# A change to a kernel

A Trainium2 kernel in Tile. Each change is traced through the code before it is run; then its result is given, and at the end why.

## The inputs

From the reference program:

~~~python
D_MODEL = 1024
BATCH = 1
SEQ = 512
DEPTH = 2
HEAD_DIM = 64
N_Q_HEADS = 8
N_KV_HEADS = 2
GQA_GROUP = N_Q_HEADS // N_KV_HEADS
WINDOW = 128
ROPE_THETA = 10000.0
RET_HEADS = 4
RET_QK_DIM = 128
RET_V_DIM = 2 * RET_QK_DIM
RET_CHUNK = 128
RET_THETA = 10000.0
D_FF = 4 * D_MODEL
EPS = 1e-6
ATT_Q = N_Q_HEADS * HEAD_DIM
ATT_KV = N_KV_HEADS * HEAD_DIM
RET_QK = RET_HEADS * RET_QK_DIM
RET_V = RET_HEADS * RET_V_DIM
SPLIT_SIZES = (ATT_Q, ATT_KV, ATT_KV, RET_QK, RET_QK, RET_V, RET_V, D_MODEL, D_MODEL)
W_IN = sum(SPLIT_SIZES)
SPLIT_POINTS = tuple(int(v) for v in np.cumsum(SPLIT_SIZES)[:-1])
GRID_W = 64
CTX_LEN = 256
D_MIX = D_MODEL
D_MLSTM = D_MIX // 2
D_NA = D_MIX - D_MLSTM
H_MLSTM = D_MLSTM // HEAD_DIM
H_NA = D_NA // HEAD_DIM
N_GATE = 4 * H_MLSTM
D_IN = 4 * D_MLSTM + 3 * D_NA + N_GATE
MLSTM_CHUNK = 64
NA_ROWS_MAX = 8
NA_COLS = 16
D_FF_2 = 4 * D_MODEL
N_MOD = 6
ROPE_BASE = 10000.0
F_BIAS_LO = 3.0
F_BIAS_HI = 6.0
_drawn_inputs = setup_inputs
def setup_inputs(seed=0):
    out = dict(first_inputs(seed))
    for name, value in second_inputs(seed + 1).items():
        if name != "x":
            out[name + "_2"] = value
    return out
def setup_inputs(seed=0):
    import zlib
    import numpy as np
    out = dict(_drawn_inputs(seed))
    spreads = {}
    factors = {'sinks': 6.938,
     'norm1_g_2': 5.777,
     'mlstm_norm_g_2': 8.0,
     'rpb_2': 8.0,
     'norm2_g_2': 4.381,
     'final_g_2': 2.844}
    for name, (base, spread) in spreads.items():
        noise = np.random.default_rng([zlib.crc32(name.encode()), seed]).standard_normal(out[name].shape)
        drawn = base * np.exp(spread * noise) if base else spread * noise
        out[name] = jnp.asarray(drawn.astype(out[name].dtype))
    for name, factor in factors.items():
        out[name] = (out[name] * factor).astype(out[name].dtype)
    return out
~~~

## The kernel

This version passes the check below. Parts that the changes do not touch are left out, as marked.

~~~python
import itertools
import numpy as np
import concourse.bass as bass
from concourse import mybir
F32 = mybir.dt.float32
F32R = mybir.dt.float32r
AF = mybir.ActivationFunctionType
ALU = mybir.AluOpType
AX = mybir.AxisListType
PSUM = bass.MemoryType.PSUM
NEG = -1.0e30
EPS = 1e-6
T = 512
D = 1024
KT = 8
NU = 53
FF = 4096
Z_IN = 6912
def host_constants():
    c = {}
    c["c_id"] = np.eye(128, dtype=np.float32)
    pos = np.arange(T, dtype=np.float64)
# ... lines 23 to 30 left out
    ret = np.stack([np.cos(ang), np.sin(ang) * sgn[:, None]], 1)
    c["c_rot"] = np.concatenate([rope, ret], 1).astype(np.float32)
    q = np.arange(128)[:, None]
    k = np.arange(256)[None]
    rel = q + 128 - k
    c["c_band"] = np.where((rel >= 0) & (rel < 128), 0.0, NEG).astype(np.float32)
    lg = np.log(1.0 - 2.0 ** (-5.0 - np.arange(4)))
    j = np.arange(128)[:, None]
    i = np.arange(T)[None]
    d = np.where(i >= j, np.exp(lg[:, None, None] * np.maximum(i - j, 0)[None]), 0.0)
    c["c_dec"] = np.ascontiguousarray((d * 128.0 ** -0.5).transpose(1, 0, 2)).astype(np.float32)
    tok = np.arange(T)
    invf = 10000.0 ** (-np.arange(16) / 16.0)
    ang = np.concatenate([invf[:, None] * (tok // 64)[None], invf[:, None] * (tok % 64)[None]], 0)
    ang = ang[p % 32]
    sgn = np.where((p % 64) < 32, -1.0, 1.0)
    c["c_axial"] = np.stack([np.cos(ang), np.sin(ang) * sgn[:, None]], 1).astype(np.float32)
    s = np.arange(128)[:, None]
    t = np.arange(128)[None]
    c["c_tri"] = np.stack([np.where(t >= s, 0.0, NEG), np.where(t <= s, 0.0, NEG)], 1).astype(np.float32)
    rst = np.ones((64, T))
    rst[:32, 0::128] = 0.0
    rst[32:, 127::128] = 0.0
    c["c_rst"] = rst.astype(np.float32)
    sel = np.zeros((64, 8, 128))
    for pr in range(4):
        for d in range(2):
            for m in range(128):
                sel[32 * d + 2 * pr + m // 64, 2 * pr + d, m] = 1.0
    c["c_sel"] = sel.astype(np.float32)
    qc = (np.arange(128) % 16)[:, None]
    def win(lo, kc):
        return np.where((kc >= lo) & (kc <= lo + 15), 0.0, NEG)
    def patch(c0, w):
        return np.tile(np.arange(c0, c0 + w), 8)[None]
    first = np.maximum(qc, 8)
    last = np.minimum(qc, 8)
    c["c_win"] = np.concatenate([win(first, patch(16, 16)), win(first, patch(8, 8)),
                                 win(qc, patch(0, 16)), win(qc, patch(16, 16)),
                                 win(last, patch(0, 16)), win(last, patch(16, 8))], 1).astype(np.float32)
    return c
def lay_out(a):
    r = np.pad(np.asarray(a), ((0, 0), (0, 0), (0, 0), (8, 8)))
    return np.ascontiguousarray(r[:, :, ::-1, ::-1])
def woven(main, nmain, side, nside):
    j = 0
    for i, _ in enumerate(main):
        while side is not None and j * nmain < (i + 1) * nside:
            j += 1
            if next(side, StopIteration) is StopIteration:
                side = None
        yield
    if side is not None:
        yield from side
def weave(main, nmain, side, nside):
    run(woven(main, nmain, side, nside))
def run(*gens):
    for g in gens:
        for _ in g:
            pass
def staged(n, *stages):
    for i in range(n + len(stages) - 1):
        for d in reversed(range(len(stages))):
            if 0 <= i - d < n:
                stages[d](i - d)
        yield
def chain(*gens):
    for g in gens:
        yield from g
class Net:
    def __init__(self, tc, A, out):
        self.tc = tc
        self.nc = tc.nc
        self.A = A
        self.out = out
        self.n = 0
        self.marks = None
    def mark(self, label):
        if self.marks is not None:
            self.marks.append((self.nc.next_id(), label))
    def nm(self, base):
        self.n += 1
        return f"{base}_{self.n}"
    def pool(self, name, bufs=1, space=None):
        if space is None:
            return self.tc.tile_pool(name=name, bufs=bufs)
        return self.tc.tile_pool(name=name, bufs=bufs, space=space)
    def t(self, pool, shape, dt=F32, tag=None, bufs=None):
        tag = tag or self.nm("t")
        kw = {} if bufs is None else {"bufs": bufs}
        return pool.tile(shape, dt, name=self.nm(tag), tag=tag, **kw)
    def u(self, n=T, dt=F32):
        return self.t(self.up, [128, T], dt, "u")[:, :n]
    def ps(self, tag):
        return self.t(self.pp[tag], [128, 512], F32, tag)
    def packed(self, n):
        while True:
            if n == T:
                yield self.u()
            else:
                two = self.u()
                yield two[:, 0:n]
                yield two[:, n : 2 * n]
    def pair(self, n):
        if n == T:
            return self.u(T, F32R), self.u(T, F32R)
        t = self.u(T, F32R)
        return t[:, 0:n], t[:, n : 2 * n]
    def split(self, src, n=T, into=None):
        nc = self.nc
        hi, lo = into or self.pair(n)
        nc.scalar.activation(hi, src, AF.Copy)
        nc.vector.tensor_tensor(lo, src, hi.bitcast(F32), op=ALU.subtract)
        return hi, lo
    def scaled_split(self, src, g):
        nc = self.nc
        hi, lo = self.pair(T)
        nc.scalar.activation(hi, src, AF.Copy, scale=g)
        nc.vector.scalar_tensor_tensor(lo, src, g, hi.bitcast(F32), op0=ALU.mult, op1=ALU.subtract)
        return hi, lo
    def w_load(self, ap, kt, cols):
        st = self.t(self.wp, [128, 2048], F32, "wst", 2)
        v = st[:, : kt * cols].rearrange("p (k c) -> p k c", k=kt)
        self.nc.sync.dma_start(out=v, in_=ap.rearrange("(k p) c -> p k c", p=128))
        return v
    def w_split(self, v, kt, cols):
        nc = self.nc
        hi = self.t(self.wp, [128, 1024], F32R, "whi", 3)
        lo = self.t(self.wp, [128, 1024], F32R, "wlo", 3)
        h = hi[:, : kt * cols].rearrange("p (k c) -> p k c", k=kt)
        l = lo[:, : kt * cols].rearrange("p (k c) -> p k c", k=kt)
        nc.scalar.activation(h, v, AF.Copy)
        nc.vector.tensor_tensor(l, v, h.bitcast(F32), op=ALU.subtract)
        return h, l
    def w_tiles(self, ap, kt):
        C = ap.shape[1]
        per = 2048 // (kt * 128)
        for c0 in range(0, C, per * 128):
            n = min(per * 128, C - c0)
            v = self.w_load(ap[:, c0 : c0 + n], kt, n)
            for j in range(0, n, 128):
                yield self.w_split(v[:, :, j : j + 128], kt, 128)
    def mm3(self, ps, wh, wl, xh, xl, first, last):
        mm = self.nc.tensor.matmul
        mm(out=ps, lhsT=wh, rhs=xh, start=first, stop=False)
        mm(out=ps, lhsT=wh, rhs=xl, start=False, stop=False)
        mm(out=ps, lhsT=wl, rhs=xh, start=False, stop=last)
    def gemm_t(self, w, xs, n, kt, order=None):
        wh, wl = w
        ps = self.ps("g")[:, :n]
        order = list(order or range(kt))
        for k in order:
            self.mm3(ps, wh[:, k], wl[:, k], xs[k][0], xs[k][1], k == order[0], k == order[-1])
        return ps
    def products(self, ap, xs, n, kt, sink, order=None):
        for i, w in enumerate(self.w_tiles(ap, kt)):
            sink(i, self.gemm_t(w, xs, n, kt, order))
            yield
    def tok_products(self, ap, xs, nb, evac):
        cols = ap.shape[1]
        kper = 1024 // cols
# ... lines 192 to 195 left out
        mm = self.nc.tensor.matmul
        for b in range(nb):
# ... lines 198 to 206 left out
            yield
    def sq_acc(self, acc, src, first, n=T):
        nc = self.nc
        if first:
            nc.scalar.activation(acc, src, AF.Square)
        else:
            s = self.u(n)
            nc.scalar.activation(s, src, AF.Square)
            nc.vector.tensor_tensor(acc, acc, s, op=ALU.add)
    def rstd_cols(self, col, v, n):
        nc = self.nc
        sh = list(col.shape)
        m, s, y = [self.t(self.sp, [128, 16], F32, f"rs{i}", 2)[:, : sh[1]] for i in range(3)]
        nc.vector.tensor_scalar(m, v, 1.0 / n, EPS, op0=ALU.mult, op1=ALU.add)
        nc.scalar.activation(s, m, AF.Sqrt)
        nc.vector.reciprocal(s, s)
        nc.vector.tensor_tensor(y, s, s, op=ALU.mult)
        nc.vector.tensor_tensor(y, y, m, op=ALU.mult)
        nc.vector.tensor_scalar(y, y, -0.5, 1.5, op0=ALU.mult, op1=ALU.add)
        nc.vector.tensor_tensor(col, s, y, op=ALU.mult)
    def tok_sums(self, ps, accs, nb):
        mm = self.nc.tensor.matmul
        for b in range(nb):
            for i, a in enumerate(accs):
                mm(out=ps[:, b : b + 1], lhsT=a[:, b * 128 : (b + 1) * 128], rhs=self.ones[:, 0:1],
                   start=i == 0, stop=i == len(accs) - 1)
    def bcast(self, ps, col, nb):
        for b in range(nb):
            self.nc.tensor.matmul(out=ps[:, b * 128 : (b + 1) * 128],
                                  lhsT=col[:, b : b + 1].broadcast_to([128, 128]),
                                  rhs=self.ident, start=True, stop=True)
    def rms_end(self, acc, square=False, n=T):
        nc = self.nc
        nb = n // 128
# ... lines 241 to 250 left out
        row = self.u(n)
        nc.vector.tensor_copy(row, pb[:, :n])
        return col, row
    def transposes(self, srcs, n):
        for k in range(KT):
            ps = self.ps("g")
            for b in range(n // 128):
                self.nc.tensor.transpose(ps[:, b * 128 : (b + 1) * 128],
                                         srcs[b][k // 4][:, (k % 4) * 128 : (k % 4 + 1) * 128], self.ident)
            yield k, ps[:, :n]
    def load_tokens(self, ap, n):
        srcs = []
        for b in range(n // 128):
            srcs.append([self.u(), self.u()])
            for c in range(2):
                self.nc.sync.dma_start(out=srcs[b][c], in_=ap[b * 128 : (b + 1) * 128, c * T : (c + 1) * T])
        return srcs
    def get_x(self, d, n=T):
        src = self.packed(n)
        xs = []
        for k in range(KT):
            xs.append(next(src))
            self.nc.sync.dma_start(out=xs[k], in_=d[k])
        return xs
    def put_x(self, xs, d):
        for k in range(KT):
            self.nc.sync.dma_start(out=d[k], in_=xs[k])
    def swap_dma(self, dst, src, kind):
        dma = self.nc.sync.dma_start
        if kind == 0:
            for b in range(4):
                dma(out=dst[32 * b : 32 * b + 32], in_=src[32 * (b ^ 1) : 32 * (b ^ 1) + 32])
        else:
            dma(out=dst[0:128:2], in_=src[1:128:2])
            dma(out=dst[1:128:2], in_=src[0:128:2])
    def rotate(self, ps, cos, sin, kind):
        nc = self.nc
        z, zs = self.u(), self.u()
        nc.scalar.activation(z, ps, AF.Copy)
        self.swap_dma(zs, z, kind)
        nc.vector.tensor_tensor(z, z, cos, op=ALU.mult)
        nc.gpsimd.tensor_tensor(zs, zs, sin, op=ALU.mult)
        nc.vector.tensor_tensor(z, z, zs, op=ALU.add)
        return z
    def key_pairs(self, z, p0, n):
        nc = self.nc
        h2, l2 = self.pair(n)
        src = z[p0 : p0 + 64]
        nc.scalar.activation(h2[0:64], src, AF.Copy)
        nc.scalar.activation(h2[64:128], src, AF.Copy)
        same = h2[p0 : p0 + 64].bitcast(F32)
        nc.vector.tensor_tensor(l2[0:64], src, same, op=ALU.subtract)
        nc.vector.tensor_tensor(l2[64:128], src, same, op=ALU.subtract)
        return h2, l2
    def query_stack(self, z, p0, n, perm=None):
        nc = self.nc
        qs = self.u(n, F32R)
        o = 64 - p0
        src = z[p0 : p0 + 64]
        a, b = qs[p0 : p0 + 64], qs[o : o + 64]
        if perm is not None:
            src, a, b = perm(src, False), perm(a, True), perm(b, True)
        nc.scalar.activation(a, src, AF.Copy)
        nc.vector.tensor_tensor(b, src, a.bitcast(F32), op=ALU.subtract)
        return qs
    def consts(self):
        nc, A = self.nc, self.A
        cp = self.cp
        self.ident = self.t(cp, [128, 128])
        nc.sync.dma_start(out=self.ident, in_=A["c_id"])
        self.ones = self.t(cp, [128, 1])
        nc.gpsimd.memset(self.ones, 1.0)
    def attention(self, zq, zk, av, sink8, ao):
        nc = self.nc
        V = nc.vector
        mm = nc.tensor.matmul
        keys, qs, pairs, units = {}, {}, {}, {}
        def prep(p):
            if p % 2 == 0:
                keys[p // 2] = self.key_pairs(zk, 64 * (p // 2), T)
            qs[p] = [self.query_stack(zq[p], 64 * j, T) for j in range(2)]
        def scores(i):
            p, b = divmod(i, 4)
            if i == 0:
                prep(0)
            if b == 0:
                pairs[p] = [self.t(self.bp, [128, 4, 2], F32, tag, 3) for tag in ("mx", "den")]
            if b == 2 and p < 3:
                prep(p + 1)
            kh, kl = keys[p // 2]
            nb = 1 if b == 0 else 2
            nk = 128 * nb
            k0 = (b + 1 - nb) * 128
            S = self.ps("s").rearrange("p (j k) -> p j k", j=2)
            mx, den = pairs[p][:2]
            ss = self.u().rearrange("p (j k) -> p j k", j=2)
            nm = self.t(self.bp, [128, 2], F32, "nm", 3)
            for j in range(2):
                lq = qs[p][j][:, b * 128 : (b + 1) * 128]
                mm(out=S[:, j, :nk], lhsT=lq, rhs=kh[:, k0 : k0 + nk], start=True, stop=False)
                mm(out=S[:, j, :nk], lhsT=lq, rhs=kl[:, k0 : k0 + nk], start=False, stop=True)
            for j in range(2):
                V.tensor_tensor_reduce(ss[:, j, :nk], S[:, j, :nk], self.band[:, 256 - nk :], 1.0,
                                       sink8[:, 2 * p + j : 2 * p + j + 1], ALU.add, ALU.max, mx[:, b, j : j + 1])
            V.tensor_scalar(nm, mx[:, b], -0.125, None, op0=ALU.mult)
            for j in range(2):
                nc.scalar.activation(ss[:, j, :nk], ss[:, j, :nk], AF.Exp, bias=nm[:, j : j + 1], scale=0.125,
                                     accum_out=den[:, b, j : j + 1])
            units[i] = (nb, k0, ss)
        def turn(i):
            nb, k0, ss = units[i]
            pt = self.ps("t")
            for c in range(nb):
                for j in range(2):
                    nc.tensor.transpose(pt[:, (2 * c + j) * 128 : (2 * c + j + 1) * 128],
                                        ss[:, j, c * 128 : (c + 1) * 128], self.ident)
            P = self.u()
            if i % 2 == 0:
                nc.scalar.activation(P[:, : 256 * nb], pt[:, : 256 * nb], AF.Copy)
            else:
                V.tensor_copy(P[:, : 256 * nb], pt[:, : 256 * nb])
            units[i] = (nb, k0, P)
        def values(i):
            p, b = divmod(i, 4)
            nb, k0, P = units[i]
            if b == 0:
                pairs[p].append(self.na_pair())
            po = pairs[p][2]
            g = 64 * (p // 2)
            for j in range(2):
                for c in range(nb):
                    mm(out=po[:, b, j], lhsT=P[:, (2 * c + j) * 128 : (2 * c + j + 1) * 128],
                       rhs=av[:, k0 // 128 + c, g : g + 64], start=c == 0, stop=c == nb - 1)
            if b == 3:
                mx, den, _ = pairs[p]
                V.tensor_tensor(mx, sink8[:, 2 * p : 2 * p + 2].unsqueeze(1).broadcast_to([128, 4, 2]), mx, op=ALU.subtract)
                nc.scalar.activation(mx, mx, AF.Exp, scale=0.125)
                V.tensor_tensor(den, den, mx, op=ALU.add)
                pairs[p] = self.na_norm(po, den, 4)
        def finish(i):
            if i % 4 == 3:
                self.na_finish(pairs[i // 4], 4, None, ao)
# ... lines 393 to 431 left out
    def silu_gate(self, ps, row):
        nc = self.nc
        z, s = self.u(), self.u()
        nc.vector.tensor_tensor(z, ps, row, op=ALU.mult)
        nc.scalar.activation(s, z, AF.Sigmoid)
        nc.gpsimd.tensor_tensor(z, z, s, op=ALU.mult)
        return z
    def sig_gate(self, ps, row):
        nc = self.nc
        z = self.u()
        nc.vector.tensor_tensor(z, ps, row, op=ALU.mult)
        nc.scalar.activation(z, z, AF.Sigmoid)
        return z
    def mlp(self, w1, w2, xs, n, done, parts=4):
        nc = self.nc
        F = FF // parts
        for q in range(parts):
            us = []
            def up(i, ps):
                r = self.u(n)
                nc.scalar.activation(r, ps, AF.Relu)
                nc.vector.tensor_tensor(r, r, ps, op=ALU.mult)
                us.append(self.split(r, n))
            yield from self.products(w1[:, q * F : (q + 1) * F], xs, n, KT, up)
            yield from self.products(w2[q * F : (q + 1) * F, :], us, n, F // 128, lambda m, ps: done(q, m, ps))
# ... lines 457 to 487 left out
    def final_norm(self, xs, acc, hx):
        _, row = self.rms_end(acc)
        yield
        acc = self.u()
        for k in range(KT):
            self.nc.vector.scalar_tensor_tensor(xs[k], xs[k], self.gm[:, 4, k : k + 1], row, op0=ALU.mult, op1=ALU.mult)
            self.sq_acc(acc, xs[k], k == 0)
            yield
        yield from self.modulate(xs, acc, self.mods[0], 0, 0, T, hx)
        self.put_x(xs, self.xd)
# ... lines 498 to 501 left out
        col, row = self.rms_end(acc)
# ... lines 503 to 513 left out
        def projections():
            for h in range(4):
                for o in (768, 1280):
                    yield from self.products(
                        w_in[:, o + 128 * h : o + 128 * h + 128], hs, T, KT,
                        lambda i, ps: qk.append(self.split(self.rotate(ps, rot[:, 2], rot[:, 3], 1))))
                v = self.t(self.bp, [128, 4, 256], F32, "rv", 4)
                vs.append(v)
                yield from self.tok_products(
                    w_in[:, 1792 + 256 * h : 2048 + 256 * h], hs, 4,
                    lambda b, ps: nc.scalar.activation(v[:, b], ps, AF.Copy, scale=col[:, b : b + 1]))
# ... lines 525 to 529 left out
        def ret_gates(h):
            return self.products(w_in[:, 2816 + 256 * h : 3072 + 256 * h], hs, T, KT,
                                 lambda i, ps: gates.append(self.silu_gate(ps, row)))
        def mix_gates(m):
            for o in (3840, 4864):
                yield from self.products(w_in[:, o + 128 * m : o + 128 * m + 256], hs, T, KT,
                                         lambda i, ps: sg.append(self.sig_gate(ps, row)))
        def ret(h):
            return self.retention(h, qk[2 * h], qk[2 * h + 1], vs[h], lambda: gates[2 * h : 2 * h + 2], rt)
# ... lines 539 to 543 left out
        mx = []
# ... lines 545 to 565 left out
        hs = []
        def add_mix(m, ps):
            nc.vector.tensor_tensor(xs[m], xs[m], ps, op=ALU.add)
            hs.append(self.scaled_split(xs[m], gm[:, 2 + l, m : m + 1]))
            self.sq_acc(acc, xs[m], m == 0)
        run(self.products(A["w_out"][l], mx, T, KT, add_mix))
        _, r2 = self.rms_end(acc, square=True)
# ... lines 573 to 575 left out
        def done(q, m, ps):
            t = self.u()
            nc.vector.tensor_tensor(t, ps, r2, op=ALU.mult)
            nc.vector.tensor_tensor(xs[m], xs[m], t, op=ALU.add)
            if q == 3:
                if l == 0:
                    nxt.append(self.scaled_split(xs[m], gm[:, 1, m : m + 1]))
                self.sq_acc(acc2, xs[m], m == 0)
# ... lines 584 to 590 left out
    def store_x(self, xs, dst):
        nc = self.nc
        for b in range(4):
            for c in range(2):
                o = self.u()
                ps = self.ps("g")
                for k in range(4):
                    nc.tensor.transpose(ps[:, k * 128 : (k + 1) * 128], xs[4 * c + k][:, b * 128 : (b + 1) * 128], self.ident)
                nc.vector.tensor_copy(o, ps)
                nc.sync.dma_start(out=dst[b * 128 : (b + 1) * 128, c * T : (c + 1) * T], in_=o)
    def vec_cols(self):
        nc, A = self.nc, self.A
        self.vc = self.t(self.cp, [128, 2, 128])
        rows = self.u()
# ... lines 605 to 657 left out
        _, row = self.rms_end(acc, n=n)
# ... lines 659 to 680 left out
        bias = self.t(self.bp, [128, 1], F32, "gb", 2)
# ... lines 682 to 686 left out
    def gate_rows(self, ps, bias, n, m0, res):
        nc = self.nc
        nch = n // 128
        V = nc.vector
        row = lambda: self.u(n)[0:64]
# ... lines 692 to 698 left out
        nc.scalar.activation(e, e, AF.Exp, scale=-1.0)
        s = row()
        V.tensor_scalar(s, e, 2.0, None, op0=ALU.add)
        V.reciprocal(s, s)
        V.tensor_tensor(s, s, e, op=ALU.mult)
        V.tensor_tensor(e, s, s, op=ALU.mult)
# ... lines 705 to 709 left out
        V.scalar_tensor_tensor(p, p, 1.0, s, op0=ALU.add, op1=ALU.mult)
        V.tensor_scalar(fz, fz, 0.0, None, op0=ALU.min)
# ... lines 712 to 721 left out
        V.tensor_tensor_scan(m[fw], fz[fw], ig[fw], i_fw, op0=ALU.add, op1=ALU.max)
        V.tensor_tensor_scan(m[bw, ::-1], fz[bw, ::-1], ig[bw, ::-1], i_bw, op0=ALU.add, op1=ALU.max)
        V.tensor_tensor_scan(b[fw], rst[fw], fz[fw], 0.0, op0=ALU.mult, op1=ALU.add)
# ... lines 725 to 727 left out
        V.tensor_tensor(a, b, m, op=ALU.subtract)
# ... lines 729 to 745 left out
        V.tensor_tensor(g(tmp), g(a), mb(0), op=ALU.add)
# ... lines 747 to 763 left out
    def gate_cols(self, rows, n):
        nc = self.nc
        V = nc.vector
# ... lines 767 to 785 left out
    def mlstm_states(self, km, vaug, gates, C, n, st):
        nc = self.nc
        V = nc.vector
# ... lines 789 to 822 left out
    def mlstm_out(self, km, qm, vaug, gates, n, st, so, ys):
        nc = self.nc
        V = nc.vector
        dr, cols, _, _ = gates
# ... lines 827 to 830 left out
        def weights(i):
# ... lines 832 to 843 left out
            W = Ws[i] = self.u(n)
# ... lines 845 to 849 left out
        def scores(i):
            p, j, d = i // 4, i // 2 % 2, i % 2
            p0 = 64 * j
            if d == 0:
                S = Ss[i] = self.ps("s")
                for c in range(nch):
                    cs = slice(128 * c, 128 * c + 128)
                    nc.tensor.matmul(out=S[:, cs], lhsT=km[p][p0 : p0 + 64, cs], rhs=qm[p][p0 : p0 + 64, cs], start=True, stop=True)
            V.scalar_tensor_tensor(Ws[i], Ss[i - d][:, :n], 0.125, Ws[i], op0=ALU.mult, op1=ALU.mult)
        def outs(i):
            p, j, d = i // 4, i // 2 % 2, i % 2
            h, p0 = 2 * p + j, 64 * j
            W = Ws.pop(i)
# ... lines 863 to 874 left out
            H = Hs[p].rearrange("p (c j e) -> p c j e", j=2, e=64)
# ... lines 876 to 882 left out
            if i % 4 == 3:
                self.head_norm(Hs[p], p, so, n)
        def turn(i):
            if i % 4 != 3:
                return
            ps = self.ps("t")
            for c in range(nch):
                nc.tensor.transpose(ps[:, 128 * c : 128 * c + 128], Hs[i // 4][:, 128 * c : 128 * c + 128], self.ident)
            ys.append(self.split(ps[:, :n], n))
        return staged(16, weights, lambda i: None, scores, outs, lambda i: None, turn)
    def head_norm(self, H, p, so, n):
        nc = self.nc
        V = nc.vector
# ... lines 896 to 900 left out
        V.tensor_reduce(mu, hv, axis=AX.X, op=ALU.add)
        V.tensor_scalar(mu, mu, -1.0 / 64, None, op0=ALU.mult)
        V.tensor_tensor(hv, hv, wide(mu), op=ALU.add)
# ... lines 904 to 906 left out
        for c in range(nch):
            cs = slice(128 * c, 128 * c + 128)
            nc.gpsimd.tensor_tensor(H[:, cs], H[:, cs], so[c][:, 128 * p : 128 * p + 128], op=ALU.mult)
        self.rstd_cols(rs, var, 64)
        V.tensor_tensor(hv, hv, wide(rs), op=ALU.mult)
    def out_gate(self, w, hs, n, l, so):
        nc = self.nc
        mg = self.u()
        nc.sync.dma_start(out=mg, in_=self.A["mlstm_norm_g_2"][l].unsqueeze(0).broadcast_to([128, T]))
        so += [self.u() for _ in range(n // 128)]
        for c0 in range(0, T, 256):
            yield from self.tok_products(
                w[:, 1536 + c0 : 1792 + c0], hs, n // 128,
                lambda b, ps: nc.scalar.activation(so[b][:, c0 : c0 + 256], ps, AF.Sigmoid))
        for b in range(n // 128):
            nc.gpsimd.tensor_tensor(so[b], so[b], mg, op=ALU.mult)
    def proj(self, w, hs, n, res, scale=1.0):
        src = self.packed(n)
        def sink(i, ps):
            res.append(next(src))
            self.nc.scalar.activation(res[-1], ps, AF.Copy, scale=scale)
        return self.products(w, hs, n, KT, sink)
    def v_aug(self, w, hs, n, st):
        nc = self.nc
        nch = n // 128
        va = st["va"] = self.t(self.bp, [128, 4, 8, 65], F32, "va", 1)[:, :nch]
        nc.gpsimd.memset(va[:, :, :, 64:65], 1.0)
        for c0 in range(0, T, 256):
            yield from self.tok_products(
                w[:, c0 : c0 + 256], hs, nch,
                lambda b, ps: nc.scalar.activation(va[:, b, c0 // 64 : c0 // 64 + 4, 0:64],
                                                   ps.rearrange("p (h e) -> p h e", e=64), AF.Copy))
    def na_pair(self, tag="o"):
        return self.ps(tag).rearrange("p (b j e) -> p b j e", j=2, e=64)
    def na_norm(self, po, den, nb):
        V = self.nc.vector
        V.reciprocal(den[:, 0:nb], den[:, 0:nb])
        ot = self.u(128 * nb)
        V.tensor_tensor(ot.rearrange("p (b e) -> p b e", e=64), po[:, 0:nb].rearrange("p b j e -> p (b j) e"),
                        den[:, 0:nb].rearrange("p b j -> p (b j)").unsqueeze(2).broadcast_to([128, 2 * nb, 64]), op=ALU.mult)
        return ot
    def na_finish(self, ot, nb, perm, ys):
        nc = self.nc
        n = 128 * nb
        pt = self.ps("t")
        for b in range(nb):
            nc.tensor.transpose(pt[:, 128 * b : 128 * b + 128], ot[:, 128 * b : 128 * b + 128], self.ident)
        hi, lo = self.pair(n)
        src = pt[:, :n]
        a, b_, s = (hi, lo, src) if perm is None else (perm(hi, False), perm(lo, False), perm(src, True))
        nc.scalar.activation(a, s, AF.Copy)
        nc.vector.tensor_tensor(b_, s, a.bitcast(F32), op=ALU.subtract)
        ys.append((hi, lo))
    def na_ctx(self, zq, zk, vc, ys):
        nc = self.nc
        mm = nc.tensor.matmul
        heads, pairs, units = {}, {}, {}
        def prep(h):
            heads[h] = (self.key_pairs(zk[h // 2], 64 * (h % 2), 256), self.query_stack(zq[h // 2], 64 * (h % 2), 256))
        def scores(i):
            h, b = divmod(i, 2)
            if i == 0:
                prep(0)
            if b == 0 and h < 7:
                prep(h + 1)
            if i % 4 == 0:
                pairs[h // 2] = [self.t(self.bp, [128, 4, 2], F32, "nden", 3)]
            (kh, kl), qs = heads[h]
            S = self.ps("s")[:, 0:256]
            lq = qs[:, 128 * b : 128 * b + 128]
            mm(out=S, lhsT=lq, rhs=kh, start=True, stop=False)
            mm(out=S, lhsT=lq, rhs=kl, start=False, stop=True)
            mx = self.t(self.bp, [128, 2], F32, "nmx", 3)[:, 0:1]
            nc.vector.tensor_reduce(mx, S, axis=AX.X, op=ALU.max)
            nc.vector.tensor_scalar(mx, mx, -1.0, None, op0=ALU.mult)
            P = units[i] = self.u(256)
            nc.scalar.activation(P, S, AF.Exp, bias=mx, accum_out=pairs[h // 2][0][:, b, h % 2 : h % 2 + 1])
        def turn(i):
            P = units[i]
            pt = self.ps("t")
            for c in range(2):
                nc.tensor.transpose(pt[:, 128 * c : 128 * c + 128], P[:, 128 * c : 128 * c + 128], self.ident)
            PT = units[i] = self.u(256)
            nc.vector.tensor_copy(PT, pt[:, 0:256])
        def values(i):
            h, b = divmod(i, 2)
            p, j = h // 2, h % 2
            PT = units.pop(i)
            if i % 4 == 0:
                pairs[p].append(self.na_pair())
            den, po = pairs[p]
            for c in range(2):
                mm(out=po[:, b, j], lhsT=PT[:, 128 * c : 128 * c + 128], rhs=vc[c][:, 64 * h : 64 * h + 64],
                   start=c == 0, stop=c == 1)
            if i % 4 == 3:
                pairs[p] = self.na_norm(po, den, 2)
        def finish(i):
            if i % 4 == 3:
                self.na_finish(pairs[i // 4], 2, None, ys)
        return staged(16, scores, turn, values, finish)
    def bias_table(self, l, h):
        nc = self.nc
        raw = self.t(self.bp, [128, 8, 32], F32, "braw", 2)
        rp = self.A["rpb_pad"]
        for qr in range(8):
            off = rp[l, h, qr, 0:1].offset
            src = bass.AP(rp.tensor, off, [[1, 16], [47, 8], [1, 32]])
            nc.sync.dma_start(out=raw[16 * qr : 16 * qr + 16], in_=src)
        tb = self.t(self.bp, [128, 640], F32, "btab", 2)
        rv = raw[:, ::-1, ::-1]
        o = 0
        for c0, w in ((16, 16), (8, 8), (0, 16), (16, 16), (0, 16), (16, 8)):
            d = lambda ap: ap[:, o : o + 8 * w].rearrange("p (r c) -> p r c", r=8)
            nc.gpsimd.tensor_tensor(d(tb), rv[:, :, c0 : c0 + w], d(self.win), op=ALU.add)
            o += 8 * w
        return tb
    def na_x(self, l, zq, zk, V, zkc, vc, ys):
        nc = self.nc
        mm = nc.tensor.matmul
        grid = lambda ap: ap.rearrange("p (r c) -> p r c", c=64)
        def perm(ap, out):
            if out:
                return ap.rearrange("p (b r c) -> p r b c", b=4, r=8)
            return ap.rearrange("p (r b c) -> p r b c", r=8, b=4)
        blocks = [(0, [(0, 8, 16), (3, 0, 8)]), (192, [(0, 8, 16), (1, 24, 16)]),
                  (192, [(1, 24, 16), (2, 40, 16)]), (448, [(2, 40, 16), (3, 56, 8)])]
        heads, pairs, units = {}, {}, {}
        def prep(h):
            p, p0 = h // 2, 64 * (h % 2)
            heads[h] = (self.key_pairs(zk[p], p0, T), self.key_pairs(zkc[p], p0, 256),
                        self.query_stack(zq[p], p0, T, perm), self.bias_table(l, h))
        def scores(i):
            h, b = divmod(i, 4)
            o, pieces = blocks[b]
            if i == 0:
                prep(0)
            if b == 1 and h < 7:
                prep(h + 1)
            if i % 8 == 0:
                pairs[h // 2] = [self.t(self.bp, [128, 4, 2], F32, "nden", 3)]
            (kh, kl), (ch, cl), qs, tb = heads[h]
            S = self.ps("s")
            lq = qs[:, 128 * b : 128 * b + 128]
            mm(out=S[:, 0:256], lhsT=lq, rhs=ch, start=True, stop=False)
            mm(out=S[:, 0:256], lhsT=lq, rhs=cl, start=False, stop=True)
            mx = self.t(self.bp, [128, 2], F32, "nmx", 3)
            nc.vector.tensor_reduce(mx[:, 0:1], S[:, 0:256], axis=AX.X, op=ALU.max)
            c1 = 256 + 8 * sum(w for _, _, w in pieces)
            if c1 == 512:
                c0 = pieces[0][1]
                view = lambda ap: grid(ap)[:, :, c0 : c0 + 32].rearrange("p r (j c) -> p j r c", j=2)
                mm(out=S[:, 256:512], lhsT=lq, rhs=view(kh), start=True, stop=False)
                mm(out=S[:, 256:512], lhsT=lq, rhs=view(kl), start=False, stop=True)
            else:
                q0 = 256
                for (_, c0, w) in pieces:
                    out = S[:, q0 : q0 + 8 * w]
                    mm(out=out, lhsT=lq, rhs=grid(kh)[:, :, c0 : c0 + w], start=True, stop=False)
                    mm(out=out, lhsT=lq, rhs=grid(kl)[:, :, c0 : c0 + w], start=False, stop=True)
                    q0 += 8 * w
            nc.vector.tensor_tensor_reduce(S[:, 256:c1], S[:, 256:c1], tb[:, o : o + c1 - 256], 1.0, mx[:, 0:1],
                                           ALU.add, ALU.max, mx[:, 1:2])
            nc.vector.tensor_scalar(mx[:, 1:2], mx[:, 1:2], -1.0, None, op0=ALU.mult)
            P = units[i] = self.u()
            nc.scalar.activation(P[:, :c1], S[:, :c1], AF.Exp, bias=mx[:, 1:2], accum_out=pairs[h // 2][0][:, b, h % 2 : h % 2 + 1])
        def rows(b):
            return (slice(0, 64), slice(0, 128), slice(0, 128), slice(64, 128))[b]
        def turn(i):
            b = i % 4
            P = units[i]
            ks = rows(b)
            pt = self.ps("t")
            for c in range(3):
                nc.tensor.transpose(pt[:, 128 * c : 128 * c + 128], P[:, 128 * c : 128 * c + 128], self.ident)
            PT = units[i] = self.u()
            if b in (1, 2):
                nc.tensor.transpose(pt[:, 384:512], P[:, 384:512], self.ident)
            else:
                mm(out=pt[ks, 384:512], lhsT=P[:, 384:448], rhs=self.ident, start=True, stop=True)
            nc.scalar.activation(PT[:, 0:192], pt[:, 0:192], AF.Copy)
            nc.vector.tensor_copy(PT[:, 192:384], pt[:, 192:384])
            nc.vector.tensor_copy(PT[ks, 384:512], pt[ks, 384:512])
        def values(i):
            h, b = divmod(i, 4)
            p = h // 2
            PT = units.pop(i)
            if i % 8 == 0:
                pairs[p].append(self.na_pair())
            den, po = pairs[p]
            out = po[:, b, h % 2]
            hs = slice(64 * h, 64 * h + 64)
            ks = rows(b)
            (v0, _, _), (v1, _, _) = blocks[b][1]
            mm(out=out, lhsT=PT[:, 0:128], rhs=vc[0][:, hs], start=True, stop=False)
            mm(out=out, lhsT=PT[:, 128:256], rhs=vc[1][:, hs], start=False, stop=False)
            mm(out=out, lhsT=PT[:, 256:384], rhs=V[v0][:, hs], start=False, stop=False)
            mm(out=out, lhsT=PT[ks, 384:512], rhs=V[v1][ks, hs], start=False, stop=True)
            if i % 8 == 7:
                pairs[p] = self.na_norm(po, den, 4)
        def finish(i):
            if i % 8 == 7:
                self.na_finish(pairs[i // 8], 4, perm, ys)
        return staged(32, scores, turn, values, finish)
    def na_values(self, w, hs, V):
        nc = self.nc
        zs = []
        def sink(i, ps):
            z = self.u()
            g = ps.rearrange("p (r c) -> p r c", c=64)
            nc.scalar.activation(z[:, 0:384].rearrange("p (b r c) -> p r b c", b=3, r=8),
                                 g[:, :, 8:56].rearrange("p r (b c) -> p r b c", c=16), AF.Copy)
            nc.vector.tensor_copy(z[:, 384:448].rearrange("p (r c) -> p r c", r=8), g[:, :, 0:8])
            nc.vector.tensor_copy(z[:, 448:512].rearrange("p (r c) -> p r c", r=8), g[:, :, 56:64])
            zs.append(z)
        yield from self.products(w, hs, T, KT, sink)
        for b in range(4):
            ps = self.ps("t")
            for i in range(4):
                nc.tensor.transpose(ps[:, 128 * i : 128 * i + 128], zs[i][:, 128 * b : 128 * b + 128], self.ident)
            V.append(self.u())
            nc.scalar.activation(V[b], ps, AF.Copy)
    def tok_values(self, w, hs, v):
        nc = self.nc
        v += [self.u() for _ in range(2)]
        for c0 in range(0, T, 256):
            yield from self.tok_products(w[:, c0 : c0 + 256], hs, 2,
                                         lambda b, ps: nc.scalar.activation(v[b][:, c0 : c0 + 256], ps, AF.Copy))
    def na_proj(self, l, hs, n, s, need_out=True):
        w = self.A["w_in_2"][l]
        s["k"], s["v"], s["q"] = [], [], []
        yield from self.proj(w[:, 2560:3072], hs, n, s["k"])
        if n == T:
            yield from self.na_values(w[:, 3072:3584], hs, s["v"])
        else:
            yield from self.tok_values(w[:, 3072:3584], hs, s["v"])
        if need_out:
            yield from self.proj(w[:, 2048:2560], hs, n, s["q"], 0.125)
    def ml_proj(self, l, hs, n, s, m0, need_out=True):
        nc, A = self.nc, self.A
        w = A["w_in_2"][l]
        gw, bias = self.gate_weights(w, l)
        ps = self.gemm_t(gw, hs, n, KT)
        rows = []
        gates = self.gate_rows(ps, bias, n, m0, rows)
        next(gates)
        yield
        if n == T:
            rope = [self.u(), self.u()]
            for i in range(2):
                nc.sync.dma_start(out=rope[i], in_=A["c_axial"][:, i])
        for nm, c0 in (("km", 512), ("qm", 0)):
            s[nm] = []
            if nm == "qm" and not need_out:
                continue
            if n == T:
                g = self.products(w[:, c0 : c0 + 512], hs, n, KT,
                                  lambda i, ps: s[nm].append(self.rotate(ps, rope[0], rope[1], 0)))
            else:
                g = self.proj(w[:, c0 : c0 + 512], hs, n, s[nm])
            if nm == "km":
                yield from woven(chain(g, self.v_aug(w[:, 1024:1536], hs, n, s)), 3, gates, 3)
                s["gates"] = self.gate_cols(rows, n)
            else:
                yield from g
    def ml_run(self, s, n, st, so=None, ys=None):
        m0C = st.get("C")
        yield from self.mlstm_states(s["km"], s["va"], s["gates"], m0C, n, st)
        if ys is not None:
            yield from self.mlstm_out(s["km"], s["qm"], s["va"], s["gates"], n, st, so, ys)
    def mix_out(self, l, xs, ys, mod, c, n):
        V = self.nc.vector
        acc = self.u(n)
        def add(m, ps):
            V.scalar_tensor_tensor(xs[m], ps, mod[:, 16 + m, c : c + 1], xs[m], op0=ALU.mult, op1=ALU.add)
            self.sq_acc(acc, xs[m], m == 0, n)
        return acc, self.products(self.A["w_out_2"][l], ys, n, KT, add, [4, 5, 6, 7, 0, 1, 2, 3])
    def mlp2(self, l, xs, hs, mod, c, n, acc, parts):
        V = self.nc.vector
        def done(q, m, ps):
            V.scalar_tensor_tensor(xs[m], ps, mod[:, 40 + m, c : c + 1], xs[m], op0=ALU.mult, op1=ALU.add)
            if q == parts - 1:
                self.sq_acc(acc, xs[m], m == 0, n)
        return self.mlp(self.A["w_mlp1_2"][l], self.A["w_mlp2_2"][l], hs, n, done, parts)
    def ctx_start(self):
        nc = self.nc
        self.cacc = self.u(256)
        src = self.packed(256)
        xc = []
        for k, ps in self.transposes(self.load_tokens(self.A["ctx_2"][0], 256), 256):
            xc.append(next(src))
            nc.vector.tensor_copy(xc[k], ps)
            self.sq_acc(self.cacc, xc[k], k == 0, 256)
        yield
        self.put_x(xc, self.cd)
        self.hc = []
        yield from self.modulate(xc, self.cacc, self.mods[0], 0, 1, 256, self.hc)
    def second_block(self, xs, acc):
        C = 256
        with self.pool("b2") as self.bp:
            self.tri = self.const_load("c_tri", [128, 2, 128])
            self.win = self.const_load("c_win", [128, 640])
            mods = self.mods
            hc = self.hc
            sc, stc, sx = {}, {}, {}
            ym, yn, so = [], [], []
            w = self.A["w_in_2"]
            self.mark("ctxna0")
            hx = []
            weave(self.na_proj(0, hc, C, sc), 12, self.final_norm(xs, acc, hx), 18)
            weave(chain(self.ml_proj(0, hc, C, sc, None), self.out_gate(w[0], hc, C, 0, so)), 17,
                  self.na_ctx(sc["q"], sc["k"], sc["v"], yn), 19)
            self.mark("xna0")
            weave(self.na_proj(0, hx, T, sx), 12, self.ml_run(sc, C, stc, so, ym), 25)
            xc = self.get_x(self.cd, C)
            cacc, g = self.mix_out(0, xc, ym + yn, mods[0], 1, C)
            run(g)
            self.mark("xnab0")
            ym, yn, so = [], [], []
            weave(chain(self.ml_proj(0, hx, T, sx, stc["m"]), self.out_gate(w[0], hx, T, 0, so)), 25,
                  self.na_x(0, sx["q"], sx["k"], sx["v"], sc["k"], sc["v"], yn), 35)
            self.mark("xml0")
            hc = []
# ... lines 1229 to 1242 left out
            hx = []
            weave(chain(self.na_proj(1, hc, C, sc, False), self.ml_proj(1, hc, C, sc, None, False)), 8,
                  self.modulate(xs, xacc, mods[1], 0, 0, T, hx), 9)
            self.put_x(xs, self.xd)
# ... lines 1247 to 1261 left out
            for k in range(KT):
                self.nc.vector.scalar_tensor_tensor(xs[k], xs[k], self.vc[:, 1, 16 + k : 17 + k], row,
                                                    op0=ALU.mult, op1=ALU.mult)
            self.store_x(xs, self.out[0])
    def mix_in(self, l, ys):
        xs = self.get_x(self.xd)
        acc, g = self.mix_out(l, xs, ys, self.mods[l], 0, T)
        run(g)
        hx = []
        return xs, hx, self.modulate(xs, acc, self.mods[l], 1, 0, T, hx)
    def const_load(self, nm, sh):
        t = self.t(self.bp, sh)
        self.nc.sync.dma_start(out=t, in_=self.A[nm])
        return t
    def build(self):
        P = self.pool
        with P("cc") as self.cp, P("ww") as self.wp, P("hh") as self.hp, P("ss") as self.sp, P("uu", NU) as self.up, \
                P("dd", 1, bass.MemoryType.DRAM) as self.dp, \
                P("pg", 3, PSUM) as pg, P("ps", 2, PSUM) as ps, P("pt", 2, PSUM) as pt, P("po", 1, PSUM) as po:
            self.pp = {"g": pg, "s": ps, "t": pt, "o": po}
            self.xd = [self.t(self.dp, [128, T]) for _ in range(KT)]
            self.cd = [self.t(self.dp, [128, 256]) for _ in range(KT)]
            self.second_block(*self.first_block())
def kernel(**inputs):
# ... lines 1286 to 1290 left out
    given.update(host_constants())
    nc = _bacc.Bacc("TRN2", target_bir_lowering=False, num_devices=1)
    arrays, aps = {}, {}
    for name, a in given.items():
        arrays[f"in_{name}"] = a
        aps[name] = nc.dram_tensor(f"in_{name}", a.shape, mybir.dt.from_np(a.dtype), kind="ExternalInput").ap()
    out = nc.dram_tensor("out_0", (1, T, D), F32, kind="ExternalOutput").ap()
# ... lines 1298 to 1302 left out
~~~

## The check

Each version is built for the chip and then run in the instruction-level simulator with its race detector on. The run must end, and the outputs must be finite and agree with the reference within bounds. A version can fail by a data race, a semaphore race, a deadlock, NaN or inf, wrong values, a read of memory that it has not written, or a refusal by the build. The simulator fills memory that was never written with NaN and refuses most reads of bytes that still belong to an earlier tile. Tile gives a tile its slot at its first write; tiles of one tag take their slots in the order in which the code first writes them, while other ready work may be reordered; a deadlock over slots is found when the kernel is built. The race detector takes semaphore waits and drains, with what follows from them, as order. Queue order serves between TensorE's matmuls and transposes, except in the row-tile case below; on another engine it does not order a compute instruction's write after an earlier compute instruction's read, whatever the distance. It also counts as data races, when nothing orders them, two engines on one PSUM bank and 32-partition quadrant, reads included; two matmuls from different row tiles of one tiling mode into one bank and quadrant; and two Pool instructions in which different Q7 cores both read or both write the same 16 partitions, the cores being counted from each operand's start partition. A wait on an engine's compute instruction covers its earlier compute instructions. Most reads of SBUF or PSUM bytes last written under another tensor's name are refused, padding included.

## Change 1, to the kernel above

~~~diff
--- before.py
+++ after.py
@@ -1098,15 +1098,15 @@
             ks = rows(b)
             (v0, _, _), (v1, _, _) = blocks[b][1]
             mm(out=out, lhsT=PT[:, 0:128], rhs=vc[0][:, hs], start=True, stop=False)
+            mm(out=out, lhsT=PT[ks, 384:512], rhs=V[v1][ks, hs], start=False, stop=False)
             mm(out=out, lhsT=PT[:, 128:256], rhs=vc[1][:, hs], start=False, stop=False)
-            mm(out=out, lhsT=PT[:, 256:384], rhs=V[v0][:, hs], start=False, stop=False)
-            mm(out=out, lhsT=PT[ks, 384:512], rhs=V[v1][ks, hs], start=False, stop=True)
+            mm(out=out, lhsT=PT[:, 256:384], rhs=V[v0][:, hs], start=False, stop=True)
             if i % 8 == 7:
                 pairs[p] = self.na_norm(po, den, 4)
         def finish(i):
             if i % 8 == 7:
                 self.na_finish(pairs[i // 8], 4, perm, ys)
-        return staged(32, scores, turn, values, finish)
+        return staged(32, scores, lambda i: None, turn, lambda i: None, values, lambda i: None, finish)
     def na_values(self, w, hs, V):
         nc = self.nc
         zs = []
~~~

### Trace

1. The diff.
- Hunk 1a, `na_x.values`: the matmul on `PT[ks, 384:512]` and `V[v1][ks, hs]` moves from fourth to second place, and `stop=True` moves to the `PT[:, 256:384]` matmul. Touches `po` (PSUM tag "o", 1 slot), `PT` and `V` (tag "u", 53 slots).
- Hunk 1b: `staged` gets 7 stages instead of 4. The lags become scores 0, turn 2, values 4, finish 6. Touches tags "s" (2), "t" (2), "o" (1), "nden" (3), "u", and the `weave(..., 25, self.na_x(...), 35)` count.

2. Accumulation flags. The first matmul still carries `start=True`, and the moved one accumulates into the same 64 columns `po[:, b, h % 2]`. Its M is 128, as `lhsT` has 128 columns, so all four quadrants are written. Groups for different (b, j) run one after another, so a later `start=True` clears only the bits of finished groups. The sum is the same up to rounding.

3. Row tiles in the bank of `po`. `rows(b)` gives partitions 0:64 for b=0, all 128 for b=1 and b=2, and 64:128 for b=3. The check counts two matmuls from different row tiles of one tiling mode into one bank and quadrant as a race. Can b=0 (tile at row 0) meet b=3 (tile at row 64)?
- Order within a pair, i=0..7: b runs 0,1,2,3,0,1,2,3, all into one bank.
- b=0 to b=3: two full groups lie between them, before and after the change.
- b=3 (i=3) to b=0 (i=4): before, [64-row] full full full [0-row]; after, [64-row] full full, then full [0-row].
- Three full-array matmuls separate the two in both versions, at the least. No two 64-row matmuls become neighbours.
- The 64-row matmul now sits between full matmuls of its own group. These use another tiling mode, so TensorE queue order serves, and the Trainium skill, page "PSUM — Partial Sum Buffer", says matmuls start and complete in program order.

4. Bank "o" with the new lags. `staged` calls the deepest stage first.
- values(0) at tick 4 takes `na_pair()`.
- values(7) at tick 11 reads `po` in `na_norm`.
- values(8) at tick 12 takes the slot again.
- For the last pair: values(24) at tick 28, values(31) at tick 35.
The `na_norm` read precedes the next first write in code order, so one slot suffices.

5. Tag "nden", 3 slots. Tile p is first written by scores(8p) at tick 8p and last read at tick 8p+11. At tick 8p+8 two are live. Four pairs use slots 0,1,2,0, and the fourth (tick 24) follows the release of the first (tick 11).

6. Tags "s", "t", "nmx". `S` and `mx` are written and read inside `scores`, and `pt` inside `turn` or `na_finish`. None crosses a stage, so the lag does not lengthen their lives. "braw" and "btab" follow `prep`, which is called from `scores` and unchanged.

7. Dictionaries. `units[i]` is keyed by i: set at tick i, replaced at i+2, popped at i+4. `pairs[p]` is a list from tick 8p, becomes `ot` at 8p+11, and is read by finish(8p+7) at 8p+13. Each read finds its entry. `heads` is used only in `scores`.

8. Weave count. The generator now yields 32+6=38 times against `nside` 35, where the old count was 32+3=35. `woven` ends with `if side is not None: yield from side`, so the extra 3 ticks run. finish(31) at tick 37 fills `yn` before `weave` returns.

9. Could tag "u" deadlock?
- `P(i)` lives from tick i to i+2, `PT(i)` from i+2 to i+4, and `ot` for two ticks instead of one.
- Live at the end of a tick: 2 P and 2 PT, against 1 and 1 before. That adds 2, plus 1 briefly for `ot`.
- - Visible long-lived tiles during the layer-0 weave include `hx` 16, `sx` q/k/v 12, `sc` k/v 4, `km`/`qm` up to 8, rope 2, `so` and `mg` 5 late, `yn` up to 8, heads 4 to 8.
- Some of these die as heads finish, so the peak is near 53.
- The gate rows, `modulate`'s allocation (pool `hp` may hold `hx`) and the layer-1 call are left out, so the total cannot be formed.
If `hx` lies in `hp`, the margin is wide. The printed lines show growth of 2 or 3 slots but no shortage.

10. Weighing. Values, flags and small tags close. The riskiest new access is the moved 64-row matmul into `po`, closed by the full-array matmuls around it and by `rows(b)` never placing two different 64-row tiles together. A deadlock over "u" slots remains possible but is not shown. The forecast is a pass.

Verdict before the run: it passes the check (chance of passing: 66 in 100).

### Result

The version failed with a data race.

~~~text
PsumBankConflict: PSUM bank conflict (core 0): PE WRITE(o_3123_17075) and the earlier PE WRITE(o_3123_17075) both use PSUM bank 7, partitions 0-31, and nothing orders them: the earlier instruction is PE instruction #10210 and engine PE is only synchronized with PE instructions through #10186. PSUM collision: two Tensor Engine matmuls from different row tiles (stationary operands at SBUF partitions 64 and 0, tiling mode 64x128) write the same PSUM bank quadrant (partitions 0-127 and 0-127) without ordering. The PE array runs different row tiles of one tiling mode concurrently; on trn2 this is NRT error 1004 (PSUM_COLLISION) at 4 or more fp32 columns per matmul and silently wrong sums at 1-2 columns.
Prior Instruction I-17224 :  PE Matmult wait:S[DVE_49]>=1861 out=[dt.float32@o_3123_17075_set+384:[[512, 128], [1, 64]]] in=[dt.float32@u_2711_14755_set+33152:[[512, 64], [1, 64]], dt.float32@u_3133_17119_set+33152:[[512, 64], [1, 128]]] start_tensor_calc=False stop_tensor_calc=False tile_size=(64, 128) tile_position=(64, 0) 
Current Instruction I-17250 :  PE Matmult out=[dt.float32@o_3123_17075_set+64:[[512, 128], [1, 64]]] in=[dt.float32@u_2711_14755_set+448:[[512, 64], [1, 64]], dt.float32@u_3145_17181_set+384:[[512, 64], [1, 128]]] start_tensor_calc=False stop_tensor_calc=False tile_size=(64, 128) tile_position=(0, 0) 
~~~

## Trying a fix

Offset 384 at row 64 is `po[:, 3, 0]`, `values(3)`; offset 64 at row 0 is `po[:, 0, 1]`, `values(4)`. Three full-array matmuls between them give no order across 64x128 row tiles: PE is synchronized only through #10186, not #10210. With four stages, `values(3)` precedes `turn(4)` in tick 5, so the PT copies awaited by `values(4)` could cover it. Change 1's empty stage between `turn` and `values` puts `turn(4)` in tick 6, `values(3)` in tick 7, `values(4)` in tick 8; that wait falls short. An order or one row tile would repair it. Deleting that stage would leave the order to the schedule. Using all rows for b=0 and b=3, with zeros in PT's unused half, removes the hazard in both directions and keeps the lags.

~~~diff
--- before.py
+++ after.py
@@ -1087,4 +1087,6 @@
             nc.vector.tensor_copy(PT[:, 192:384], pt[:, 192:384])
             nc.vector.tensor_copy(PT[ks, 384:512], pt[ks, 384:512])
+            if b in (0, 3):
+                nc.vector.memset(PT[rows(3 - b), 384:512], 0.0)
         def values(i):
             h, b = divmod(i, 4)
@@ -1096,8 +1098,7 @@
             out = po[:, b, h % 2]
             hs = slice(64 * h, 64 * h + 64)
-            ks = rows(b)
             (v0, _, _), (v1, _, _) = blocks[b][1]
             mm(out=out, lhsT=PT[:, 0:128], rhs=vc[0][:, hs], start=True, stop=False)
-            mm(out=out, lhsT=PT[ks, 384:512], rhs=V[v1][ks, hs], start=False, stop=False)
+            mm(out=out, lhsT=PT[:, 384:512], rhs=V[v1][:, hs], start=False, stop=False)
             mm(out=out, lhsT=PT[:, 128:256], rhs=vc[1][:, hs], start=False, stop=False)
             mm(out=out, lhsT=PT[:, 256:384], rhs=V[v0][:, hs], start=False, stop=True)
~~~

All four matmuls into `po` now use 128 rows, so the 64x128 row tiles are gone from that bank. `rows(3 - b)` is exactly the missing half; `na_values` fills every row of `V[3]`, so the zeros add nothing. No tile is added, and PT's first write stays the same. The memset is on the Vector engine, avoiding Q7 core pairs. A later hidden fault, perhaps in the layer-1 code left out, is the main remaining risk. Chance of passing: 88 in 100.

The patched version passed the check.

The pass bears out the cure: `values` no longer writes `po` from a 64-row tile, and both hunks of change 1 stay. It was not run on a chip. The try misnamed the pair as `values(3)` and `values(4)`: `+33152` is 64·512+384 and the other offset is 448, so h=6 and h=7, hence `values(27)` and `values(28)`, at ticks 31 and 32. The price is one Vector memset for b=0 and b=3.

## Why change 1 failed

The check's rule decides: queue order serves between TensorE's matmuls and transposes, except in the row-tile case, so two matmuls from different row tiles of one tiling mode into one bank and quadrant need a semaphore wait or a drain to order them. Before the change that order likely came as a by-product of the `PT` copies, not from any line written for it. The reorder alone is likely harmless (not run). The Trainium skill, page "PSUM — Partial Sum Buffer", agrees on error 1004; harm on a chip with at least three full-array matmuls between stays unsettled.

The trace in hindsight. Step 3 found the rule and the kind of pair, then closed it with "Three full-array matmuls separate the two in both versions, at the least." The count is right. The step assumed that distance in the queue orders the pair. The program order that it cites covers a 64-row matmul and its full-array neighbours, not two row tiles; the same page leaves that synchronization to software.

Step 3 looked at the reorder, and no step listed the waits lost with the new `staged` call. `reversed(range(len(stages)))` with lags 2 and 4 puts `turn(i+1)` a tick before `values(i)`, where lags 1 and 2 put it just after, in the same tick.

Within one head, b=0 to b=3 is likely ordered by `turn(3)` at tick 5 following `values(0)` at tick 4, not by the groups between. Step 10 repeats the false closure. The patched version keeps seven stages and shows no "u" deadlock of step 9.

To carry over. When a change moves code around matmuls from different row tiles of one tiling mode that write one PSUM bank and quadrant, write out the new order and check that a semaphore wait, a chain of waits or a drain still orders the later matmul after the earlier one. Full-array matmuls queued between them do not count as order for the check.
